# A change to a kernel

A Trainium2 kernel in raw Bass. Each change is traced through the code before it is run; then its result is given, and at the end why.

## The inputs

From the reference program:

~~~python
D_MODEL = 1024
BATCH = 1
SEQ = 256
DEPTH = 2
A_HEADS = 4
A_KEY_DIM = 128
A_VAL_DIM = 128
A_KEY_WIDTH = A_HEADS * A_KEY_DIM
A_WIDTH = A_HEADS * A_VAL_DIM
HGRN_CHUNK = 64
B_WIDTH = D_MODEL - A_WIDTH
B_BLOCKS = 8
B_BLOCK_DIM = B_WIDTH // B_BLOCKS
B_CONV = 4
RG_C = 8.0
C_HEADS = 16
C_HEAD_DIM = D_MODEL // C_HEADS
Q_BLOCK = 128
D_FF = 2816
FFN_CONV = 3
EPS = 1e-6
N_EVEN = (DEPTH + 1) // 2
N_ODD = DEPTH // 2
EVEN_SIZES = (A_KEY_WIDTH, A_KEY_WIDTH, A_WIDTH, A_WIDTH, B_WIDTH, B_WIDTH)
EVEN_IN = sum(EVEN_SIZES)
ODD_SIZES = (D_MODEL, D_MODEL, D_MODEL, C_HEADS)
ODD_IN = sum(ODD_SIZES)
CTX_LEN = 256
GRID_W = 64
NORM_EPS = 1e-6
HY_WIDTH = 1024
HY_SHORT = 3
HY_EMB = 33
HY_BANDS = (HY_EMB - 1) // 2
HY_HIDDEN = 64
HY_TARGET = 1e-2
HY_SHORT_DECAY_PCT = 0.3
HY_LONG_DECAY_PCT = 1.5
ATT_HEADS = 8
ATT_KV_HEADS = 2
HEAD_DIM = 128
ATT_WIDTH = ATT_HEADS * HEAD_DIM
ROPE_THETA = 10000.0
EVEN_MIX = HY_WIDTH + ATT_WIDTH
EVEN_IN_2 = sum(EVEN_SPLITS)
ML_V = 256
def setup_inputs(seed=0):
    out = dict(first_inputs(seed))
    for name, value in second_inputs(seed + 1).items():
        if name != "x":
            out[name + "_2"] = value
    return out
def setup_inputs(seed=0):
    import zlib
    import numpy as np
    out = dict(_drawn_inputs(seed))
    spreads = {}
    factors = {'hgrn_lb_logits': 8.0,
     'rg_ba': 8.0,
     'rg_bx': 8.0,
     'ffn_conv_b': 4.518,
     'b_mod_2': 2.692,
     'g_pre_2': 5.813,
     'g_post_2': 7.382,
     'e_conv_b_2': 8.0,
     'e_filt_freq_2': 8.0,
     'e_q_norm_2': 8.0,
     'e_k_norm_2': 8.0,
     'o_conv_b_2': 200.0,
     'o_head_norm_2': 139.481}
    for name, (base, spread) in spreads.items():
        noise = np.random.default_rng([zlib.crc32(name.encode()), seed]).standard_normal(out[name].shape)
        drawn = base * np.exp(spread * noise) if base else spread * noise
        out[name] = jnp.asarray(drawn.astype(out[name].dtype))
    for name, factor in factors.items():
        out[name] = (out[name] * factor).astype(out[name].dtype)
    return out
~~~

## The kernel

This version passes the check below. Parts that the changes do not touch are left out, as marked.

~~~python
from contextlib import ExitStack
import math
import numpy as np
import concourse.bass as bass
from concourse import mybir
F32 = mybir.dt.float32
F32R = mybir.dt.float32r
ALU = mybir.AluOpType
ACT = mybir.ActivationFunctionType
AXX = mybir.AxisListType.X
EPS = 1e-6
RAW = 4
# ... lines 13 to 23 left out
    at, out = 0, {}
# ... lines 25 to 31 left out
    at, out = 0, {}
# ... lines 33 to 39 left out
    def done(self, *name):
        self.n += 1
        self.mark(*name)
        return self.sem, 1
# ... lines 44 to 46 left out
    def at(self, *name):
        return self.sem, self.value.get(name, 0)
    def last(self):
        return self.sem, self.n
# ... lines 51 to 53 left out
        self.done, self.mark, self.last = signal.done, signal.mark, signal.last
    def wait_ge(self, sem, value):
        if value > self.waited.get(sem.name, 0):
            self.waited[sem.name] = value
            self.e.wait_ge(sem, value)
class Counting:
    def then_inc(self, sem, n):
        return self
# ... lines 62 to 66 left out
class Ring:
    def __init__(self, tiles):
        self.tiles, self.n, self.holder, self.place, self.freed, self.held = tiles, 0, {}, {}, {}, set()
    def take(self, eng, *name):
        while self.n % len(self.tiles) in self.held:
            self.n += 1
        i = self.n % len(self.tiles)
        self.n += 1
        if i in self.holder:
            for sem, value in self.freed.get(self.holder[i], {}).values():
                eng.wait_ge(sem, value)
        self.holder[i] = name
        self.place[name] = i
        return self.tiles[i]
# ... lines 81 to 84 left out
    def drop(self, *name):
        self.held.discard(self.place[name])
    def of(self, *name):
        return self.tiles[self.place.get(name, 0)]
    def free(self, eng, *name):
        self.freed.setdefault(name, {})[eng.mine.sem.name] = eng.last()
class Stream:
    def __init__(self):
        self.plan, self.split, self.first, self.last = [], [], {}, {}
# ... lines 94 to 103 left out
    def begin(self, *label):
        self.first[label] = len(self.plan) // TPC
    def end(self, *label):
        self.last[label] = (len(self.plan) - 1) // TPC
    def opens(self, *label):
        return self.first.get(label, 0)
# ... lines 110 to 132 left out
class Kernel:
    def __init__(self, nc, ctx, dram):
# ... lines 135 to 139 left out
        self.X, self.RH, self.RAWB = sb("X", 4, 1024), sb("RH", 16384, dt=F32R), sb("RAWB", RAW, TPC * 128)
# ... lines 141 to 144 left out
        self.SM, self.MODB, self.AR = sb("SM", 320), sb("MODB", 208), sb("AR", NA)
# ... lines 146 to 148 left out
        self.DVE, self.POOL = Signal(sem("dve_done")), Signal(sem("pool_done"))
# ... lines 150 to 164 left out
        self.ps = Ring([b[:, :] for b in self.PSUM])
        self.sq = Ring(tmp[0:3])
        self.vv, self.junk = Ring(tmp[4:5]), Ring(tmp[2:4])
        self.rb = Ring([t[:, :] for t in self.RB])
        self.shifted = Ring([t[:, 256 * i:256 * i + 256] for t in self.RB for i in range(2)])
        self.gained = Ring(tmp[0:2])
# ... lines 171 to 174 left out
        self.rings = [self.at2, self.dv2, self.ps, self.sq, self.vv, self.junk, self.rb, self.shifted, self.gained,
# ... lines 176 to 209 left out
def cast_to(k, act, c):
    while k.cast <= min(c, len(k.ws.split) - 1):
        i = k.cast
        if k.ws.split[i]:
            act.wait_ge(k.s_w[i % RAW], 16 * (i // RAW + 1))
            act.wait_ge(*k.PE.at("weights", before(k, i)))
            act.e.copy(k.WH[:, i % SPL, :], k.RAWB[:, i % RAW, :]).then_inc(*act.done("wh", i))
        k.cast += 1
# ... lines 218 to 236 left out
def three(pe, o, w, x, first, last):
    (wh, wl), (xh, xl) = w, x
    pe.e.matmul(o, wh, xh, start=first, stop=False)
# ... lines 240 to 270 left out
    k.ws.end(*label, 0)
def operand(hl, k0=0):
    return lambda i: (hl[0][:, k0 + i, :], hl[1][:, k0 + i, :])
def blocks(hl):
    return lambda i, n: tuple(v[:, i, n * 128:n * 128 + 128] for v in hl)
STAGES = ["even", "ffn0", "fox", "ffn1", "even2", "odd2"]
def stat(k, s, kind, tb):
    a = 5 * (((STAGES.index(s) % 2) * 2 + "op".index(kind)) * 4 + tb)
    return [k.NS[:, a + i:a + i + 1] for i in range(5)]
def half(h):
    return slice(512 * h, 512 * h + 512)
def squares_act(k, act, s, kind, tb, h, src):
# ... lines 283 to 288 stand in the diff
    dve.e.tensor_scalar(v, c0, 1.0 / 1024, EPS, ALU.mult, ALU.add).then_inc(*dve.done(s, kind, tb, "v"))
    dve.wait_ge(*dve.last())
    dve.e.tensor_scalar(w, v, -0.5, None, ALU.mult).then_inc(*dve.done())
# ... lines 292 to 304 stand in the diff
    dve.wait_ge(*k.ACT.at(s, kind, tb, "r0"))
    dve.e.tensor_scalar(w, w, r, r, ALU.mult, ALU.mult).then_inc(*dve.done())
    dve.wait_ge(*dve.last())
    dve.e.scalar_tensor_tensor(r, w, 1.5, r, ALU.add, ALU.mult).then_inc(*dve.done(s, kind, tb, "r"))
def gained_dve(k, dve, s, tb, h, src, gain):
    t = k.gained.take(dve, s, tb, h)
    dve.e.tensor_tensor(t, src, gain, ALU.mult).then_inc(*dve.done(s, "gained", tb, h))
def residual_dve(k, dve, s, tb, h):
    x = k.X[:, tb, half(h)]
    dve.wait_ge(*k.DVE.at(s, "o", tb, "r"))
    dve.wait_ge(*k.DVE.at(s, "gained", tb, h))
    dve.e.scalar_tensor_tensor(x, k.gained.of(s, tb, h), stat(k, s, "o", tb)[3], x, ALU.mult, ALU.add).then_inc(
        *dve.done(s, "x", tb, h))
    k.gained.free(dve, s, tb, h)
# ... lines 319 to 323 left out
def diagonal_dve(k, dve, s, tb, dg):
    dve.wait_ge(k.s_cs, 16)
    dve.wait_ge(*k.DVE.at(s, "p", tb, "r"))
    dve.e.tensor_scalar(dg, k.ident, stat(k, s, "p", tb)[3], None, ALU.mult).then_inc(*dve.done(s, "diag", "p", tb))
def turn_pe(k, pe, s, q, i, n, dg, take=True):
    b = k.ps.take(pe, s, "turned", q, i) if take else k.ps.of(s, "turned", q, i)
    pe.wait_ge(*k.DVE.at(s, "diag", "p", 2 * q + n))
    for j in range(2):
        c = 128 * (2 * i + j)
        t = pe.e.matmul(b[:, 256 * j + 128 * n:256 * j + 128 * n + 128], k.X[:, 2 * q + n, c:c + 128], dg, start=True, stop=True)
# ... lines 334 to 355 left out
    i, c = j // 2, 256 * (j % 2)
    x = k.shifted.take(dve, s, q, j)
    dve.wait_ge(*k.PE.at(s, "turned", q, i, 1))
    dve.e.tensor_scalar(x, k.ps.of(s, "turned", q, i)[:, c:c + 256], gain, shift, ALU.mult, ALU.add).then_inc(
        *dve.done(s, "shifted", q, j))
    if j % 2:
        k.ps.free(dve, s, "turned", q, i)
def low_of_whole(k, eng, s, q, j, hi, lo):
    eng.wait_ge(*k.ACT.at(s, "hh", q, j))
    eng.e.tensor_tensor(lo, k.shifted.of(s, q, j), hi.bitcast(F32), ALU.subtract).then_inc(*eng.done(s, "hl", q, j))
    k.shifted.free(eng, s, q, j)
def normed_ready(k, s, qs=(0,), low=None):
# ... lines 368 to 373 stand in the diff
    def opens(self, k):
        return k.ws.opens(self.t, *{"even": ("f", 0), "fox": ("fc",), "even2": ("x1", 0), "odd2": ("gate", 0)}.get(
            self.t, ("up", 0)))
    def high(self, j):
        return self.hh[0][:, j, 256 * self.q:256 * self.q + 256]
    def low(self, j):
        return self.hh[1][:, j, 256 * self.q:256 * self.q + 256]
def seam_act(k, act, m):
    first, second = 2 * m.q, 2 * m.q + 1
    def put_out(tb, h):
        act.wait_ge(*k.PE.at(m.s, "out", tb, h))
        squares_act(k, act, m.s, "o", tb, h, k.ps.of(m.s, "out", tb, h))
    def taken_in(tb, h):
        x_ready(k, act, m.s, tb, h)
        squares_act(k, act, m.t, "p", tb, h, k.X[:, tb, half(h)])
    if m.s:
        put_out(first, 0)
        put_out(first, 1)
        root_act(k, act, m.s, "o", first)
# ... lines 393 to 414 stand in the diff
                cast_to(k, act, m.opens(k) + 1)
def seam_dve(k, dve, m, gain=0, rows=None):
    first, second = 2 * m.q, 2 * m.q + 1
    def gained(tb, h):
        dve.wait_ge(*k.ACT.at(m.s, "o", tb, "ss", h))
        gained_dve(k, dve, m.s, tb, h, k.ps.of(m.s, "out", tb, h), rows[h] if rows else k.T[4 + h][:, :])
        k.ps.free(dve, m.s, "out", tb, h)
    if m.s:
        dve.wait_ge(k.s_gain, 32 * gain)
        mean_dve(k, dve, m.s, "o", first)
        gained(first, 0)
        gained(first, 1)
# ... lines 427 to 445 stand in the diff
        rest_to(k, dve, m.opens(k))
        for n, j in enumerate(TURNS):
            if m.shift:
                whole_dve(k, dve, m.t, m.q, j, m.gain(j), m.shift(j))
                if j % 3 != 2:
                    low_of_whole(k, dve, m.t, m.q, j, m.high(j), m.low(j))
            else:
# ... lines 453 to 466 stand in the diff
            for h in range(2):
                k.ps.hold(pe, s, "out", tb, h)
    late = []
    for i in ks:
        if i < kt - 3:
            k.ws.begin(s, "out", i)
            w, c = weights(k, pe, True, name, tile(i), 0, 8)
            k.ws.end(s, "out", i)
            for sem, value in ready(i):
                pe.wait_ge(sem, value)
            for tb in range(2):
                for h in range(2):
                    mm = three(pe, k.ps.of(s, "out", tb, h), lhs(i, tb), (w[0][:, half(h)], w[1][:, half(h)]), i == 0, False)
# ... lines 480 to 482 left out
    for tb in range(2 if late else 0):
        for h, i in [(h, i) for h in range(2) for i in late] if tb else [(h, i) for i in late for h in range(2)]:
            if (tb, h) == (0, 0):
                k.ws.begin(s, "out", i)
                w, c = weights(k, pe, True, name, tile(i), 0, 8)
                k.ws.end(s, "out", i)
                k.late[i] = w, c
                for sem, value in ready(i):
                    pe.wait_ge(sem, value)
            w, c = k.late[i]
            mm = three(pe, k.ps.of(s, "out", tb, h), lhs(i, tb), (w[0][:, half(h)], w[1][:, half(h)]), i == 0, i == kt - 1)
            if (tb, h) == (1, 1):
                mm.then_inc(*pe.done("weights", c))
            elif i == kt - 1:
# ... lines 497 to 503 stand in the diff
    for i in ks:
        split(k, eng, min(k.ws.chunk(s, "out", i) + 2, k.ws.chunk(s, "out")))
def rstd_act(k, act, s, N, n, loaded=False):
    r, b = k.rb.take(act, s, "r")[:, 0:N], k.ps.of(s, "ss")[:, 0:N]
    if not loaded:
        act.e.preload_act_table_set(LNEXP)
    act.wait_ge(*k.PE.at(s, "ss"))
    act.e.activation(r, b, ACT.Ln, bias=k.c_eps, scale=1.0 / n).then_inc(*act.done(s, "ln"))
    act.wait_ge(*act.last())
    act.e.activation(r, r, ACT.Exp, scale=-0.5).then_inc(*act.done(s, "r0"))
def rstd_dve(k, dve, s, N, n):
    v, r, b = k.vv.take(dve, s, "v")[:, 0:N], k.rb.of(s, "r")[:, 0:N], k.ps.of(s, "ss")[:, 0:N]
    dve.wait_ge(*k.ACT.at(s, "ln"))
    dve.e.tensor_scalar(v, b, 1.0 / n, EPS, ALU.mult, ALU.add).then_inc(*dve.done())
    k.ps.free(dve, s, "ss")
# ... lines 519 to 526 left out
def square_sum_pe(k, pe, s, nb, N):
    b = k.ps.take(pe, s, "ss")[:, 0:N]
# ... lines 529 to 533 left out
    pe.mark(s, "ss")
def mod_pe(k, pe, u):
    g, n = divmod(u, 4)
    l, c = divmod(4 * g, 24)
    b = k.ps.hold(pe, "mod", g) if n == 0 else k.ps.of("mod", g)
    pe.wait_ge(*k.DVE.at("silu"))
    for i in (2 * n, 2 * n + 1):
        for h in range(2):
            w, end = weights(k, pe, False, f"w_mod{l}", i, c + 2 * h, 2)
            r = 32 * (2 * (i % 2) + h)
            mm = pe.e.matmul(b[r:r + 32, 0:256], k.SCC[:, 2 * i:2 * i + 32], w, start=n == 0, stop=n == 3)
    mm.then_inc(*pe.done("weights", end))
    if n == 3:
        pe.mark("mod", g)
def mod_turn_pe(k, pe, g):
    pe.wait_ge(k.s_cs, 16)
    pe.wait_ge(*k.DVE.at("modrow", g))
    rows = k.modrow[g > 3]
    for f in range(2):
        mm = pe.e.matmul(k.ps.of("mod", g)[:, 256 + 4 * f:260 + 4 * f], rows.of(g)[:, 128 * f:128 * f + 128], k.c_sum4,
                         start=True, stop=True)
    mm.then_inc(*pe.done("modt", g))
    rows.free(pe, g)
    k.ps.drop("mod", g)
def mod_row_dve(k, dve, g):
    row = k.modrow[g > 3].take(dve, g)
    dve.wait_ge(*k.PE.at("mod", g))
    dve.e.tensor_copy(row, k.ps.of("mod", g)[:, 0:256]).then_inc(*dve.done("modrow", g))
def mod_turn_dve(k, dve, g):
    l, c = divmod(4 * g, 24)
    a = 48 * l
    def by_place(x):
        return x.rearrange("p (h f q) -> p f h q", h=2, f=2)
    dve.wait_ge(*k.PE.at("modt", g))
    dve.e.tensor_tensor(by_place(k.MODC[:, a + 2 * c:a + 2 * c + 8]),
                        k.ps.of("mod", g)[:, 256:264].rearrange("p (f h q) -> p f h q", h=2, f=2),
                        by_place(k.P("bmod", a + 2 * c, 8)), ALU.add).then_inc(*dve.done())
    k.ps.free(dve, "mod", g)
    if c == 12:
        dve.wait_ge(*dve.last())
        dve.e.scalar_tensor_tensor(k.MC[:, 32 * l:32 * l + 16], k.MODC[:, a + 16:a + 32], 1.0, k.P("gpre", 16 * l, 16),
                                   ALU.add, ALU.mult).then_inc(*dve.done("modulation", l))
    if c == 20:
        dve.wait_ge(*dve.last())
        dve.e.tensor_tensor(k.MC[:, 32 * l + 16:32 * l + 32], k.MODC[:, a + 32:a + 48], k.P("gpost", 16 * l, 16),
                            ALU.mult).then_inc(*dve.done("gates", l))
def mod_unit_pe(k, pe, u, first=False):
    mod_pe(k, pe, u)
    if u % 4 == 0 and not first:
        mod_turn_pe(k, pe, u // 4 - 1)
def mod_unit_dve(k, dve, u, first=False):
    if u % 4 == 0 and not first:
        mod_turn_dve(k, dve, u // 4 - 1)
    if u % 4 == 3:
        mod_row_dve(k, dve, u // 4)
# ... lines 589 to 597 left out
def gate_rows_act(k, act, l, q, dst):
    for h in range(2):
        act.wait_ge(*k.PE.at("gaterow", l, q, h))
        act.e.activation(dst[:, half(h)], k.ps.of("gaterow", l, q, h), ACT.Copy).then_inc(*act.done("gaterow", l, q))
# ... lines 602 to 605 left out
def seams(k):
    hh, hh2 = k.rview(8192, 8, 256), k.rview(0, 8, 512)
    def diag(*at):
# ... lines 609 to 615 left out
    return {"even": Seam(None, "even", gain(0), None, diag(4096, 5120), hh),
            "ffn0": Seam("even", "ffn0", gain(16), None, diag(8192, 9216), hh),
            "fox": Seam("ffn0", "fox", gain(32), None, diag(11392, 12416), hh),
            "ffn1": Seam("fox", "ffn1", gain(48), None, diag(8448, 9472), hh),
            "even2": Seam("ffn1", "even2", gain2(0, 0), shift(0, 0), diag(11392, 12416), hh2),
            "ctx": Seam(None, "even2", gain2(0, 1), shift(0, 1), diag(11392, 12416), hh2, 1),
            "odd2": [Seam("even2", "odd2", gain2(1, q), shift(1, q), diag(*((8192, 9216), (4096, 5120))[q]), hh2, q) for q in range(2)],
            "end": Seam("odd2", None, None)}
def gains_act(k, act, n):
    for h in range(2):
        act.e.dma_start(k.T[4 + h][:, :], k.gains[n, :, half(h)]).then_inc(k.s_gain, 16)
# ... lines 627 to 631 left out
class Even:
    def __init__(self, k):
# ... lines 634 to 642 left out
        self.R, self.I = (k.X[:, 2 + i, :].rearrange("p (j t) -> p j t", j=4) for i in range(2))
# ... lines 644 to 700 left out
    for kind in "fxq":
# ... lines 702 to 710 left out
    for kind in "gy":
# ... lines 712 to 716 left out
    for kind, n, p in EVEN_STEPS:
# ... lines 718 to 722 left out
def even_act(k, act):
# ... lines 724 to 733 left out
    def first(kind, h):
        cast_to(k, act, k.ws.chunk(s, kind, h) + 2)
# ... lines 736 to 746 left out
    for h in range(4):
        act_(L.F[:, h, :], first("f", h), ACT.Sigmoid).then_inc(*act.done(s, "f", h))
        k.ps.free(act, s, "f", h)
    for h in range(4):
        act_(L.XF[:, h, :], first("x", h), ACT.Identity, bias=k.P("rcb", h),
             scale=k.P("rcw", 12 + h)).then_inc(*act.done(s, "xf", h))
    for h in range(4):
        act_(L.Q[:, h, :], first("q", h), ACT.Sigmoid).then_inc(*act.done(s, "q", h))
# ... lines 755 to 764 left out
    for h in range(4):
        act_(L.G[:, h, :], first("g", h), ACT.Tanh, scale=0.5).then_inc(*act.done(s, "g", h))
# ... lines 767 to 774 left out
    for j in range(4):
        cast_to(k, act, k.ws.chunk(s, "y", j) + 2)
# ... lines 777 to 779 left out
    for j in range(4):
        act_(L.YG[:, j, :], first("y", j), ACT.Gelu_apprx_tanh).then_inc(*act.done(s, "gelu", j))
# ... lines 782 to 790 left out
    v0 = k.ws.opens(s, "v", 0)
    for j in range(4):
        cast_to(k, act, v0 + j + 1)
        act.wait_ge(*k.DVE.at(s, "rgout", j))
        act_(L.Y[0][:, 4 + j, :], L.I[:, j, :], ACT.Copy).then_inc(*act.done(s, "yh", 4 + j))
    cast_to(k, act, k.ws.chunk(s, "v", 0) + 2)
# ... lines 797 to 800 left out
    for kind, h, p in EVEN_STEPS:
        if kind == "out":
            out_ahead(k, act, s, [h], cast_to)
# ... lines 804 to 817 left out
    out_ahead(k, act, s, [5, 6, 7], cast_to)
    seam_act(k, act, seams(k)["ffn0"])
# ... lines 820 to 841 left out
def even_dve(k, dve):
# ... lines 843 to 935 left out
    v0 = k.ws.opens(s, "v", 0)
# ... lines 937 to 953 left out
    for kind, h, p in EVEN_STEPS:
# ... lines 955 to 983 left out
    seam_dve(k, dve, seams(k)["ffn0"], 1)
def even_pool(k, pool):
# ... lines 986 to 996 left out
    for h in range(4):
        causal(h)
    seam_pool(k, pool, seams(k)["ffn0"])
class Ffn:
    def __init__(self, k, l):
        self.s = f"ffn{l}"
        self.HH = k.rview(8192, 8, 256)
        self.hid = k.ring(self.s + "h", [tuple(k.RH[:, a + 256 * i:a + 256 * i + 256] for a in (12288, 13824))
                                         for i in range(6)])
        self.GV = k.ring(self.s, [k.view(9344 + 256 * i, 256) for i in range(8)])
        self.HE, self.FW, self.ZT = k.view(4096, 256)[0:64], k.view(4352, 128)[0:64], k.view(4480, 256)[0:64]
        self.HD, self.HK = k.view(4736, 256)[0:64], k.view(4992, 256)[0:64]
# ... lines 1009 to 1015 stand in the diff
    return j - 13 if l == 1 and 12 <= j <= 16 else None
def ffn_pe(k, pe, l):
    L = Ffn(k, l)
    s = L.s
    seam_pe(k, pe, seams(k)[s])
    ready = normed_ready(k, s)
    def down(*ks):
        out_pe(k, pe, s, f"ffn_down{l}", ks, 22, lambda i, tb: tuple(v[:, 128 * tb:128 * tb + 128] for v in L.hid.of(s, i)),
               lambda i: (k.ACT.at(s, "yh", i), k.DVE.at(s, "yl", i)))
        for i in ks:
            L.hid.free(pe, s, i)
    for j in range(22):
# ... lines 1028 to 1037 stand in the diff
            if n == 0:
                pe.wait_ge(k.s_fw, 32)
                pe.e.matmul(b, L.FW[:, 0:64], L.ZT, start=True, stop=True).then_inc(*pe.done("hidden", n))
            else:
                pe.wait_ge(*k.ACT.at("hidden", 0))
                pe.e.matmul(b, L.FW[:, 64:128], L.HE, start=True, stop=True).then_inc(*pe.done("hidden", n))
        if ffn_filter(l, j) is not None:
            filter_pe(k, pe, *FILTER_STEPS[ffn_filter(l, j)])
        if ffn_ctx(l, j) is not None and ffn_ctx(l, j) >= 0:
            m = seams(k)["ctx"]
            for n in range(2):
                turn_pe(k, pe, m.t, 1, ffn_ctx(l, j), n, m.diag[n], n == 0)
        if j >= FFN_LAG:
            down(j - FFN_LAG)
    down(*range(22 - FFN_LAG, 22))
def ffn_act(k, act, l):
# ... lines 1054 to 1057 left out
    act.wait_ge(*k.DVE.at(("even", "fox")[l], "x", 1, 1))
    gains_act(k, act, 2 * l + 1)
    for j, p in FFN_STEPS:
        if p == 0:
            for m in (j, j + 22):
                cast_to(k, act, k.ws.chunk(s, "up", m) + 2)
# ... lines 1064 to 1079 left out
            if j >= FFN_LAG:
                out_ahead(k, act, s, [j - FFN_LAG], cast_to)
# ... lines 1082 to 1089 left out
    out_ahead(k, act, s, range(22 - FFN_LAG, 22), cast_to)
    act.e.preload_act_table_set(LNEXP)
    seam_act(k, act, seams(k)[("fox", "even2")[l]])
def ctx_act(k, act):
    m = seams(k)["ctx"]
    act.e.preload_act_table_set(LNEXP)
    for n in range(2):
        act.wait_ge(k.s_x[2 + n], 16)
        for h in range(2):
            squares_act(k, act, m.t, "p", 2 + n, h, k.X[:, 2 + n, half(h)])
    for n in range(2):
        root_act(k, act, m.t, "p", 2 + n)
def ctx_dve(k, dve):
    m = seams(k)["ctx"]
    for n in range(2):
        mean_dve(k, dve, m.t, "p", 2 + n)
    for n in range(2):
        root_dve(k, dve, m.t, "p", 2 + n)
        diagonal_dve(k, dve, m.t, 2 + n, m.diag[n])
# ... lines 1109 to 1118 left out
    v.tensor_scalar(x, x, 3.1415925, -3.1415925, ALU.min, ALU.max).then_inc(*dve.done())
def ffn_dve(k, dve, l):
    L, v = Ffn(k, l), dve.e
    s = L.s
    for j, p in FFN_STEPS:
        if p == 0:
            for m in (j, j + 22):
                rest_to(k, dve, k.ws.chunk(s, "up", m) + 2)
                g, b = L.GV.of(s, m), k.ps.of(s, "up", m)
                dve.wait_ge(*k.ACT.at(s, "up", m))
                for d in (1, 2):
                    v.scalar_tensor_tensor(g[:, d:256], b[:, 0:256 - d], k.P("fcw", (l * 3 + 2 - d) * 44 + m), g[:, d:256],
                                           ALU.mult, ALU.add).then_inc(*dve.done(s, "up", m))
# ... lines 1132 to 1141 stand in the diff
                v.tensor_scalar(L.HD, k.ps.of("hidden", n)[0:64, 0:256], k.P("fb" + "12"[n])[0:64], k.P("ffr")[0:64],
                                ALU.add, ALU.mult).then_inc(*dve.done())
                k.ps.free(dve, "hidden", n)
                sine_range(k, dve, L.HD, L.HK)
                dve.mark("hidden", n)
            if ffn_filter(l, j) is not None:
                filter_dve(k, dve, *FILTER_STEPS[ffn_filter(l, j)])
            if ffn_ctx(l, j) == -1:
                ctx_dve(k, dve)
            elif ffn_ctx(l, j) is not None:
                m = seams(k)["ctx"]
                for i in (2 * ffn_ctx(l, j), 2 * ffn_ctx(l, j) + 1):
                    whole_dve(k, dve, m.t, 1, i, m.gain(i), m.shift(i))
# ... lines 1155 to 1162 left out
    m = seams(k)[("fox", "even2")[l]]
    seam_dve(k, dve, m, 2 * l + 2)
def ffn_pool(k, pool, l):
# ... lines 1166 to 1180 left out
    seam_pool(k, pool, seams(k)[("fox", "even2")[l]])
class Fox:
    def __init__(self, k):
# ... lines 1184 to 1187 left out
        self.QK = [[tuple(view(10496 + 1024 * i + 512 * n + 256 * par, 256) for n in range(2)) for par in range(2)]
                   for i in range(2)]
        self.PP = k.ring("fox", [view(4608 + 256 * i, 256) for i in range(6)])
        self.PT = [view(6144 + 384 * i, 384) for i in range(4)]
        self.YS = [view(7680 + 256 * i, 256) for i in range(3)]
        self.HH, self.Y = k.rview(8192, 8, 256), k.rview(12288, 8, 256)
FOX_STEPS = rounds([4] * 16)
HEAD_ROWS = [(slice(0, 64), 64, 96), (slice(64, 128), 0, 32)]
def stats(k, i):
    i %= 16
    return (k.SM[:, 64 + 4 * i + n:64 + 4 * i + n + 1] for n in range(3))
def fox_pe(k, pe):
    L, s = Fox(k), "fox"
# ... lines 1201 to 1206 stand in the diff
    for h, p in FOX_STEPS:
        j, par = h // 2, h % 2
        if p == 0 and par == 0:
            project(k, pe, (s, "qp", j), "odd_w_in", j, operand(L.HH), 256, ready)
            project(k, pe, (s, "kp", j), "odd_w_in", 8 + j, operand(L.HH), 256, ready)
        elif p == 1:
            Q, K = L.QK[j % 2][par]
            pe.wait_ge(*k.DVE.at(s, "q", j))
            pe.wait_ge(*k.ACT.at(s, "k", j))
            pe.wait_ge(k.s_sums[j % 2], 64 * (j // 2 + 1))
            for qb in range(2):
                end = 128 * (qb + 1)
                b = k.ps.take(pe, s, "S", h, qb)
# ... lines 1220 to 1244 left out
def fox_act(k, act):
    L, s, act_ = Fox(k), "fox", act.e.activation
    act.wait_ge(*k.DVE.at("ffn0", "x", 1, 1))
    gains_act(k, act, 2)
    cast_to(k, act, k.ws.chunk(s, "fc") + 2)
# ... lines 1250 to 1256 left out
    for c in range(2):
        cast_to(k, act, k.ws.chunk(s, "v", c, 0) + 2)
# ... lines 1259 to 1273 left out
    for h, p in FOX_STEPS:
        j, par = h // 2, h % 2
        if p == 0 and par == 0:
            cast_to(k, act, k.ws.chunk(s, "qp", j) + 2)
            cast_to(k, act, k.ws.chunk(s, "kp", j) + 2)
# ... lines 1279 to 1305 left out
    out_ahead(k, act, s, range(8), cast_to)
    act.e.preload_act_table_set(LNEXP)
    seam_act(k, act, seams(k)["ffn1"])
def fox_dve(k, dve):
    L, s, v = Fox(k), "fox", dve.e
    rest_to(k, dve, k.ws.chunk(s, "fc") + 2)
    def forget():
        dve.wait_ge(*k.ACT.at(s, "gate"))
        yield from log1p_exp_neg_abs(k, dve, L.C, L.La, L.Lb)
        dve.wait_ge(*dve.last())
        v.scalar_tensor_tensor(L.C, L.N, 0.0, L.C, ALU.min, ALU.subtract).then_inc(*dve.done())
        dve.wait_ge(*dve.last())
        v.tensor_tensor_scan(L.La, k.C("ones"), L.C, 0.0, ALU.mult, ALU.add).then_inc(*dve.done())
# ... lines 1319 to 1324 stand in the diff
        for n in range(4):
            rest_to(k, dve, c0 + 2 + n)
            next(slow, None)
    whole(slow)
    for h, p in FOX_STEPS:
        j, par = h // 2, h % 2
        if p == 0 and par == 0:
            rest_to(k, dve, k.ws.chunk(s, "qp", j) + 2)
            dve.wait_ge(*k.POOL.at(s, "ones"))
            dve.wait_ge(*k.PE.at(s, "qp", j))
            dve.wait_ge(*k.PE.at(s, "S", 2 * j - 3, 1))
            for n, (r, rk, rq) in enumerate(HEAD_ROWS):
# ... lines 1337 to 1361 left out
    seam_dve(k, dve, seams(k)["ffn1"], 3)
def fox_pool(k, pool):
    L, s = Fox(k), "fox"
# ... lines 1365 to 1387 left out
    seam_pool(k, pool, seams(k)["ffn1"])
# ... lines 1389 to 1417 left out
def filter_loads_act(k, act, c):
    L, L2 = Ffn(k, 1), Even2(k)
    if c == 0:
        act.wait_ge(*k.PE.at("fox", "out", 1, 1))
        act.wait_ge(*k.PE.at("ffn1", "turned", 0, 3, 1))
        act.e.dma_start(L.FW, k.fw[:, 0:128]).then_inc(k.s_fw, 16)
        act.e.dma_start(L.ZT, k.fw[:, 2176:2432]).then_inc(k.s_fw, 16)
    else:
        act.wait_ge(*k.PE.at("even2", "h", 0, 1, 1))
        act.wait_ge(*k.DVE.at("even2", "sides", 0, 1))
# ... lines 1428 to 1430 left out
def filter_pe(k, pe, c, p):
    L, s = Even2(k), "even2"
# ... lines 1433 to 1452 left out
def filter_act(k, act, c, p):
    L, s = Even2(k), "even2"
# ... lines 1455 to 1460 left out
def filter_dve(k, dve, c, p):
    L, s, v = Even2(k), "even2", dve.e
# ... lines 1463 to 1490 left out
def filter_pool(k, pool, c, p):
    L, s = Even2(k), "even2"
# ... lines 1493 to 1508 left out
        now, last, nxt, prv = d[:, :, 1:256], x[:, :, 0:255], d[:, :, 0:255], x[:, :, 1:256]
    else:
        now, last, nxt, prv = dst[:, 1:256], b[:, 0:255], dst[:, 0:255], b[:, 1:256]
# ... lines 1512 to 1515 left out
def gate_act(k, act, s, kind, j):
    cast_to(k, act, k.ws.chunk(s, kind, j) + 2)
    x = k.at2.take(act, s, kind, j)
    act.wait_ge(*k.PE.at(s, kind, j))
    act.e.activation(x, k.ps.of(s, kind, j), ACT.Tanh, scale=0.5).then_inc(*act.done(s, kind, j))
# ... lines 1521 to 1526 left out
    dve.wait_ge(*dve.last())
    v.scalar_tensor_tensor(src, x, 0.5, src, ALU.mult, ALU.mult).then_inc(*dve.done(s, kind, j, "gated"))
    k.at2.free(dve, s, kind, j)
def split_act(k, act, s, kind, j, hi, src, ready):
    act.wait_ge(*ready)
    act.e.activation(hi, src, ACT.Copy).then_inc(*act.done(s, kind, j, "yh"))
def split_dve(k, dve, s, kind, j, lo, src, hi):
    dve.wait_ge(*k.ACT.at(s, kind, j, "yh"))
    dve.e.tensor_tensor(lo, src, hi.bitcast(F32), ALU.subtract).then_inc(*dve.done(s, kind, j, "yl"))
def even2_pe(k, pe):
    L, s = Even2(k), "even2"
    seam_pe(k, pe, seams(k)[s])
    ready = normed_ready(k, s, (0, 1), lambda k, q, i: k.POOL if q == 1 or i % 3 == 2 else k.DVE)
# ... lines 1540 to 1549 stand in the diff
                b = k.ps.take(pe, s, "gt", q, c, tb)
                c0 = 256 * q + 128 * tb
                for jj in range(4):
                    pe.wait_ge(*k.DVE.at(s, "g", 4 * c + jj))
                    t = pe.e.transpose(b[:, 128 * jj:128 * jj + 128], L.G[:, 4 * c + jj, c0:c0 + 128], k.ident)
                t.then_inc(*pe.done(s, "gt", q, c, tb))
        elif p == 1:
            for tb in range(2):
                pe.wait_ge(*k.ACT.at(s, "gt", q, c, tb))
            g = L.GT.of(s, q, c)
            for fb in range(2):
                for part in range(2):
                    b = k.ps.take(pe, s, "u", q, c, fb, part)
# ... lines 1563 to 1578 left out
    for kind, i, p in ATT_STEPS:
        if kind in "kq" and p == 0:
            project(k, pe, (s, kind, i), "e_w_in", {"k": 40, "q": 32}[kind] + i, rhs, 512, ready)
        elif kind in "kq" and p == 1:
            square_sum_pe_at2(k, pe, (s, kind, i), 512)
        elif kind in "kq":
# ... lines 1585 to 1627 left out
    for h in range(2):
        project_tokens(k, pe, (s, "half", h), "e_w_out", 8, 4 * h, blocks(L.Y), 4, 512,
# ... lines 1630 to 1633 left out
    for j in range(8):
        project(k, pe, (s, "x0", j), "e_w_in", j, rhs, 512, ready)
        if j < 6:
            mod_unit_pe(k, pe, 32 + 2 * j, j == 0)
        project(k, pe, (s, "hg", j), "e_w_in", 24 + j, rhs, 512, ready)
        if j < 6:
            mod_unit_pe(k, pe, 33 + 2 * j)
    mod_turn_pe(k, pe, 10)
# ... lines 1642 to 1668 left out
def square_sum_pe_at2(k, pe, s, N):
    b = k.ps.take(pe, s, "ss")[:, 0:N]
    pe.wait_ge(*k.ACT.at(s, "sq"))
    pe.e.matmul(b, k.ones, k.at2.of(s, "sq")[:, 0:N], start=True, stop=True).then_inc(*pe.done(s, "ss"))
    k.at2.free(pe, s, "sq")
def even2_act(k, act):
    L, s, act_ = Even2(k), "even2", act.e.activation
    for j in range(8):
        cast_to(k, act, k.ws.chunk(s, "x1", j) + 2)
        x = k.sq.take(act, s, "x1", j)
        conv3_act(k, act, s, "x1", j, x, k.P("ecw", 24 + 8 + j), k.P("ecb", 8 + j))
        cast_to(k, act, k.ws.chunk(s, "cv", j) + 2)
# ... lines 1681 to 1691 left out
    for kind, i, p in ATT_STEPS:
        if kind in "kq" and p == 0:
            dst = (L.KR if kind == "k" else L.Q)[:, i, :]
            cast_to(k, act, k.ws.chunk(s, kind, i) + 2)
# ... lines 1696 to 1701 left out
        elif kind in "kq" and p == 1:
            rstd_act(k, act, (s, kind, i), 512, 128)
        elif kind == "v":
            cast_to(k, act, k.ws.chunk(s, "v", 0) + 2)
# ... lines 1706 to 1730 left out
    for h in range(2):
        tokens_ahead(k, act, (s, "half", h), cast_to)
        for n in range(4):
            act.wait_ge(*k.PE.at(s, "half", h, n))
            act_(L.MIX[:, n, half(h)], k.ps.of(s, "half", h, n), ACT.Copy).then_inc(*act.done(s, "half", h, n))
            k.ps.free(act, s, "half", h, n)
# ... lines 1737 to 1739 left out
    for j in range(8):
        cast_to(k, act, k.ws.chunk(s, "x0", j) + 2)
# ... lines 1742 to 1745 left out
    tokens_ahead(k, act, (s, "fin", 0), cast_to)
    cast_to(k, act, k.ws.chunk(s, "fin", 1, 0))
    act.e.preload_act_table_set(LNEXP)
    lat, ctx = seams(k)["odd2"]
    def mixed(tb, h):
        act.wait_ge(*k.DVE.at(s, "mix", tb, h))
        squares_act(k, act, s, "o", tb, h, L.MIX[:, tb, half(h)])
    def taken_in(tb, h):
        x_ready(k, act, s, tb, h)
        squares_act(k, act, "odd2", "p", tb, h, k.X[:, tb, half(h)])
    def high(m, j):
        high_act(k, act, m.t, m.q, j, m.high(j), m.gain(j), m.shift(j))
    for tb in LAST:
        mixed(tb, 0)
    mixed(LAST[0], 1)
    root_act(k, act, s, "o", LAST[0])
    for n, tb in enumerate(LAST):
        if n < 3:
            mixed(LAST[n + 1], 1)
            root_act(k, act, s, "o", LAST[n + 1])
        taken_in(tb, 0)
        taken_in(tb, 1)
        root_act(k, act, "odd2", "p", tb)
        m = (lat, ctx)[tb // 2]
        if n == 1:
            cast_to(k, act, m.opens(k))
        for i, j in enumerate(TURNS if n % 2 else ()):
            high(m, j)
            if n == 1 and i in (3, 7):
                cast_to(k, act, m.opens(k) + (1 if i == 3 else 2))
def tokens_ahead(k, eng, label, split):
    for c in range(k.ws.opens(*label, 0), k.ws.chunk(*label, 0) + 1):
        split(k, eng, c + 2)
def even2_dve(k, dve):
    L, s, v = Even2(k), "even2", dve.e
# ... lines 1781 to 1794 stand in the diff
            for fb in range(2):
                ur, ui = (k.ps.of(s, "u", q, c, fb, part) for part in range(2))
                hr, hi = L.HF[:, fb, cc], L.HF[:, 2 + fb, cc]
                a = L.SPC.take(dve, s, q, c, fb, 0)
                x = (L.C1 if fb else L.SPC).take(dve, s, q, c, fb, 1)
                y = k.dv2.take(dve, s, q, c, fb)
                dve.wait_ge(*k.PE.at(s, "u", q, c, fb, 0))
                v.tensor_tensor(a, ur, hr, ALU.mult).then_inc(*dve.done())
                dve.wait_ge(*k.PE.at(s, "u", q, c, fb, 1))
                v.tensor_tensor(y, ui, hi, ALU.mult).then_inc(*dve.done())
                dve.wait_ge(*dve.last())
                v.tensor_tensor(a, a, y, ALU.subtract).then_inc(*dve.done())
                v.tensor_tensor(x, ur, hi, ALU.mult).then_inc(*dve.done())
# ... lines 1808 to 1823 left out
    for kind, i, p in ATT_STEPS:
        if kind in "kq":
            dst = (L.KR if kind == "k" else L.Q)[:, i, :]
        if kind in "kq" and p == 0:
            rest_to(k, dve, k.ws.chunk(s, kind, i) + 2)
        elif kind in "kq" and p == 1:
# ... lines 1830 to 1835 left out
        elif kind in "kq":
# ... lines 1837 to 1878 left out
    for h in range(2):
        tokens_ahead(k, dve, (s, "half", h), rest_to)
    dve.wait_ge(*k.PE.at(s, "halved"))
    for j in range(8):
# ... lines 1883 to 1888 left out
        if j < 6:
            mod_unit_dve(k, dve, 32 + 2 * j, j == 0)
        gate_dve(k, dve, s, "hg", j, L.G[:, j, :])
        split_dve(k, dve, s, "hg", j, L.Y[1][:, j, :], L.G[:, j, :], L.Y[0][:, j, :])
        if j < 6:
            mod_unit_dve(k, dve, 33 + 2 * j)
    mod_turn_dve(k, dve, 10)
    tokens_ahead(k, dve, (s, "fin", 0), rest_to)
    def mix(tb, h):
        dve.wait_ge(*k.PE.at(s, "fin", h, tb))
        dve.wait_ge(*k.ACT.at(s, "half", h, tb))
        v.tensor_tensor(L.MIX[:, tb, half(h)], L.MIX[:, tb, half(h)], k.ps.of(s, "fin", h, tb), ALU.add).then_inc(
            *dve.done(s, "mix", tb, h))
        k.ps.free(dve, s, "fin", h, tb)
    def gained(tb, h):
        dve.wait_ge(*k.ACT.at(s, "o", tb, "ss", h))
        dve.wait_ge(*k.DVE.at(s, "mix", tb, h))
        v.tensor_tensor(L.MIX[:, tb, half(h)], L.MIX[:, tb, half(h)], L.GP[tb // 2][:, half(h)], ALU.mult).then_inc(
            *dve.done(s, "gained", tb, h))
    def residual(tb, h):
        x = k.X[:, tb, half(h)]
        dve.wait_ge(*k.DVE.at(s, "o", tb, "r"))
        dve.wait_ge(*k.DVE.at(s, "gained", tb, h))
        v.scalar_tensor_tensor(x, L.MIX[:, tb, half(h)], stat(k, s, "o", tb)[3], x, ALU.mult, ALU.add).then_inc(
            *dve.done(s, "x", tb, h))
    for tb in LAST:
# ... lines 1915 to 1918 left out
    for tb in LAST:
        gained(tb, 0)
    mix(LAST[0], 1)
    mean_dve(k, dve, s, "o", LAST[0])
    gained(LAST[0], 1)
    root_dve(k, dve, s, "o", LAST[0])
    for n, tb in enumerate(LAST):
        residual(tb, 0)
        residual(tb, 1)
        if n < 3:
            mix(LAST[n + 1], 1)
            mean_dve(k, dve, s, "o", LAST[n + 1])
            gained(LAST[n + 1], 1)
            root_dve(k, dve, s, "o", LAST[n + 1])
        mean_dve(k, dve, "odd2", "p", tb)
        root_dve(k, dve, "odd2", "p", tb)
        m = (lat, ctx)[tb // 2]
        diagonal_dve(k, dve, "odd2", tb, m.diag[tb % 2])
        if n == 1:
            rest_to(k, dve, m.opens(k))
        for i, j in enumerate(TURNS if n % 2 else ()):
# ... lines 1940 to 1942 left out
            if n == 1 and i in (3, 7):
                rest_to(k, dve, m.opens(k) + (1 if i == 3 else 2))
    mod_row_dve(k, dve, 11)
def even2_pool(k, pool):
    L, s = Even2(k), "even2"
# ... lines 1948 to 1952 left out
class Odd2:
    def __init__(self, k):
# ... lines 1955 to 1969 left out
        self.junk = k.ring("o2junk", [k.T[4][:, 256 * i:256 * i + 256] for i in range(2)])
# ... lines 1971 to 1991 left out
    for kind, h, m in EARLY:
# ... lines 1993 to 2006 left out
        for kind, h, m in EARLY:
# ... lines 2008 to 2012 left out
def odd2_pe(k, pe):
# ... lines 2014 to 2022 left out
    for u in range(44, 48):
        mod_pe(k, pe, u)
    seam_pe(k, pe, lat)
    early_rest_pe(k, pe, s, L.HH, normed_ready(k, s, (0,), low))
    k.ps.drop(s, "gate", 0)
    for p in range(2):
        if p == 1:
            mod_turn_pe(k, pe, 11)
# ... lines 2031 to 2068 left out
    for h, p in ODD2_STEPS:
        j = h // 2
        if p == 0:
# ... lines 2072 to 2074 left out
            else:
                k.ps.drop(s, "k", h)
# ... lines 2077 to 2107 left out
def odd2_act(k, act):
# ... lines 2109 to 2124 left out
    for p in range(2):
        cast_to(k, act, k.ws.chunk(s, "v", p, 0) + 2)
        values(p)
    def silu(kind, h, dst):
        cast_to(k, act, k.ws.chunk(s, kind, h) + 2)
# ... lines 2130 to 2137 left out
    def weights_of(h, d):
# ... lines 2139 to 2147 left out
        for n in range(2):
# ... lines 2149 to 2152 left out
            act.wait_ge(*k.DVE.at(s, "diag", h, d, n))
# ... lines 2154 to 2163 left out
    for h, p in ODD2_STEPS:
# ... lines 2165 to 2182 left out
        elif p == 2:
# ... lines 2184 to 2190 left out
            if h > 5:
                cast_to(k, act, k.ws.chunk(s, "oz"[n], j, 0))
        elif p == 4:
            kind = "oz"[n]
            cast_to(k, act, k.ws.chunk(s, kind, j, 0) + 3)
# ... lines 2196 to 2201 left out
        elif p == 6:
            if j < 2:
                cast_to(k, act, k.ws.chunk(s, "v", j + 2, 0) + 2)
            ss, v, w, r, c = norm_columns(k, j)
            for qb in range(2):
                for hh in range(2):
                    junk = L.junk.take(act, j, hh, qb)
                    act.wait_ge(*k.DVE.at(s, "ho", j, qb))
                    act_(junk, L.HS[j % 2][:, qb, 256 * hh:256 * hh + 256], ACT.Square, scale=0.5,
                         accum_out=ss[:, 2 * hh + qb:2 * hh + qb + 1]).then_inc(*act.done(s, "ss", j))
                    L.junk.free(act, j, hh, qb)
            if j == 3:
                cast_to(k, act, k.ws.chunk(s, "out", 3))
# ... lines 2215 to 2223 left out
    out_ahead(k, act, s, range(11), cast_to)
# ... lines 2225 to 2228 left out
    out_ahead(k, act, s, range(11, 16), cast_to)
    act.e.preload_act_table_set(LNEXP)
    seam_act(k, act, seams(k)["end"])
def odd2_dve(k, dve):
# ... lines 2233 to 2271 left out
    for p in range(2):
        c0 = k.ws.opens(s, "v", p, 0)
        for n in range(4):
            rest_to(k, dve, c0 + n + 2)
            if (p, n) == (0, 3):
                mod_turn_dve(k, dve, 11)
# ... lines 2278 to 2288 left out
    def weights_of(h, d):
# ... lines 2290 to 2292 left out
        for n in range(2):
            dg, c = slice(128 * n, 128 * n + 128), 8 * (4 * d + n) + h
            v.scalar_tensor_tensor(W[:, n, dg], nm[:, dg], L.AC[:, c:c + 1], k.C("trib" if d else "trif"), ALU.add,
                                   ALU.add).then_inc(*dve.done(s, "diag", h, d, n))
# ... lines 2297 to 2320 left out
    for h, p in ODD2_STEPS:
# ... lines 2322 to 2355 left out
        elif p == 6:
# ... lines 2357 to 2364 left out
            ss, va, w, r, c = norm_columns(k, j)
            dve.wait_ge(*k.ACT.at(s, "ss", j))
            v.tensor_scalar(va, ss, 1.0 / 256, None, ALU.mult).then_inc(*dve.done(s, "v", j))
            v.tensor_scalar(w, ss, 1.0 / 256, EPS, ALU.mult, ALU.add).then_inc(*dve.done(s, "w", j))
# ... lines 2369 to 2395 left out
    seam_dve(k, dve, seams(k)["end"], 0, [L.GP[:, half(h)] for h in range(2)])
# ... lines 2397 to 2437 left out
def sp_program(k, e):
    sp = Engine(e, Signal(k.s_out))
    n1 = k.COFF["cols"][0] + 8
    for c in range(len(k.ws.split)):
        if c == 0:
            for i in range(2):
                e.dma_start(k.X[:, i, :], k.x[i]).then_inc(k.s_x[i], 16)
# ... lines 2445 to 2450 left out
        if c == 40:
            sp.wait_ge(*k.DVE.at("even", "yl", 7))
            for i in range(2):
                e.dma_start(k.X[:, 2 + i, :], k.ctx[i]).then_inc(k.s_x[2 + i], 16)
# ... lines 2455 to 2462 left out
    for tb in range(2):
        for h in range(2):
            x_ready(k, sp, "odd2", tb, h)
            e.dma_start(k.out[tb, :, half(h)], k.X[:, tb, half(h)]).then_inc(k.s_out, 16)
# ... lines 2467 to 2492 left out
def constants():
# ... lines 2494 to 2519 left out
    for s in range(2):
        for half in range(2):
            cols[32 * half + s::64, 4 + 2 * half + s] = 1
# ... lines 2523 to 2617 left out
~~~

## The check

Each version is built for the chip and then run in the instruction-level simulator with its race detector on. The run must end, and the outputs must be finite and agree with the reference within bounds. A version can fail by a data race, a semaphore race, a deadlock, NaN or inf, wrong values, a read of memory that it has not written, or a refusal by the build. The simulator fills memory that was never written with NaN and refuses most reads of bytes that still belong to an earlier tile.

## Change 1, to the kernel above

~~~diff
--- before.py
+++ after.py
@@ -283,6 +283,15 @@
     junk = k.junk.take(act, s, kind, tb, h)
     act.e.activation(junk, src, ACT.Square, accum_out=stat(k, s, kind, tb)[h]).then_inc(*act.done(s, kind, tb, "ss", h))
     k.junk.free(act, s, kind, tb, h)
+def squares_dve(k, dve, s, tb):
+    x = k.X[:, tb, half(1)]
+    junk = k.gained.take(dve, s, "p", tb)
+    dve.wait_ge(*dve.last())
+    dve.e.tensor_tensor_reduce(junk, x, x, 1.0, 0.0, ALU.mult, ALU.add, stat(k, s, "p", tb)[1]).then_inc(
+        *dve.done(s, "p", tb, "ss", 1))
+    k.gained.free(dve, s, "p", tb)
+def summed(k, s, kind, tb):
+    return (k.DVE if s in SEAM_GROUP and kind == "p" and tb < 2 else k.ACT).at(s, kind, tb, "ss", 1)
 def mean_dve(k, dve, s, kind, tb):
     c0, c1, v, r, w = stat(k, s, kind, tb)
     dve.wait_ge(*k.ACT.at(s, kind, tb, "ss", 0))
@@ -292,13 +301,13 @@
 def root_act(k, act, s, kind, tb):
     c0, c1, v, r, w = stat(k, s, kind, tb)
     act.wait_ge(*k.DVE.at(s, kind, tb, "v"))
-    act.wait_ge(*k.ACT.at(s, kind, tb, "ss", 1))
+    act.wait_ge(*summed(k, s, kind, tb))
     act.e.activation(r, c1, ACT.Ln, bias=v, scale=1.0 / 1024).then_inc(*act.done())
     act.wait_ge(*act.last())
     act.e.activation(r, r, ACT.Exp, scale=-0.5).then_inc(*act.done(s, kind, tb, "r0"))
 def root_dve(k, dve, s, kind, tb):
     c0, c1, v, r, w = stat(k, s, kind, tb)
-    dve.wait_ge(*k.ACT.at(s, kind, tb, "ss", 1))
+    dve.wait_ge(*summed(k, s, kind, tb))
     dve.wait_ge(*dve.last())
     dve.e.scalar_tensor_tensor(w, c1, -0.5 / 1024, w, ALU.mult, ALU.add).then_inc(*dve.done())
     dve.wait_ge(*dve.last())
@@ -368,6 +377,7 @@
     return lambda i: [w for q in qs for w in (k.ACT.at(s, "hh", q, i), (low(k, q, i) if low else k.DVE).at(s, "hl", q, i))]
 TURNS = [0, 2, 4, 6, 1, 3, 5, 7]
 LAST = [2, 3, 0, 1]
+SEAM_GROUP = {"ffn0": 0, "fox": 2, "ffn1": 3, "even2": 4}
 class Seam:
     def __init__(self, s, t, gain, shift=None, diag=None, hh=None, q=0):
         self.s, self.t, self.gain, self.shift, self.diag, self.hh, self.q = s, t, gain, shift, diag, hh, q
@@ -393,22 +403,19 @@
         put_out(second, 0)
         if m.t:
             taken_in(first, 0)
+            root_act(k, act, m.t, "p", first)
         put_out(second, 1)
         root_act(k, act, m.s, "o", second)
         if m.t:
-            taken_in(first, 1)
-            root_act(k, act, m.t, "p", first)
-            cast_to(k, act, m.opens(k))
+            taken_in(second, 0)
+            root_act(k, act, m.t, "p", second)
     else:
-        taken_in(first, 0)
-        taken_in(first, 1)
-        root_act(k, act, m.t, "p", first)
+        for tb in (first, second):
+            taken_in(tb, 0)
+            taken_in(tb, 1)
+            root_act(k, act, m.t, "p", tb)
     if m.t:
-        taken_in(second, 0)
-        taken_in(second, 1)
-        root_act(k, act, m.t, "p", second)
-        if not m.s:
-            cast_to(k, act, m.opens(k))
+        cast_to(k, act, m.opens(k))
         for n, j in enumerate(TURNS):
             high_act(k, act, m.t, m.q, j, m.high(j), m.gain(j), m.shift and m.shift(j))
             if n == 3:
@@ -427,19 +434,26 @@
         root_dve(k, dve, m.s, "o", first)
         residual_dve(k, dve, m.s, first, 0)
         residual_dve(k, dve, m.s, first, 1)
+        if m.t:
+            squares_dve(k, dve, m.t, first)
         mean_dve(k, dve, m.s, "o", second)
+        if m.t:
+            mean_dve(k, dve, m.t, "p", first)
         gained(second, 0)
         if m.t:
-            mean_dve(k, dve, m.t, "p", first)
+            root_dve(k, dve, m.t, "p", first)
+            diagonal_dve(k, dve, m.t, first, m.diag[0])
         gained(second, 1)
         root_dve(k, dve, m.s, "o", second)
         residual_dve(k, dve, m.s, second, 0)
         residual_dve(k, dve, m.s, second, 1)
-    if m.t:
-        if not m.s:
-            mean_dve(k, dve, m.t, "p", first)
+        if m.t:
+            squares_dve(k, dve, m.t, second)
+    elif m.t:
+        mean_dve(k, dve, m.t, "p", first)
         root_dve(k, dve, m.t, "p", first)
         diagonal_dve(k, dve, m.t, first, m.diag[0])
+    if m.t:
         mean_dve(k, dve, m.t, "p", second)
         root_dve(k, dve, m.t, "p", second)
         diagonal_dve(k, dve, m.t, second, m.diag[1])
@@ -453,14 +467,23 @@
                 low_dve(k, dve, m.t, m.q, j, m.high(j), m.low(j), m.gain(j))
             if n == 3:
                 rest_to(k, dve, m.opens(k) + 1)
+        if m.s and m.t in SEAM_GROUP:
+            mod_row_dve(k, dve, SEAM_GROUP[m.t])
 def seam_pool(k, pool, m):
     for j in TURNS:
         if m.shift and j % 3 == 2:
             low_of_whole(k, pool, m.t, m.q, j, m.high(j), m.low(j))
 def seam_pe(k, pe, m):
+    if m.s and m.t in SEAM_GROUP:
+        g = SEAM_GROUP[m.t]
+        for u in range(4 * g, 4 * g + 4):
+            mod_pe(k, pe, u)
     for n in range(2):
         for i in range(4):
             turn_pe(k, pe, m.t, m.q, i, n, m.diag[n], n == 0)
+    if m.s and m.t in SEAM_GROUP:
+        for h in range(2):
+            k.ps.drop(m.s, "out", 1, h)
 def out_pe(k, pe, s, name, ks, kt, lhs, ready, tile=lambda i: i):
     if ks[0] == 0:
         for tb in range(2):
@@ -497,7 +520,8 @@
                 mm.then_inc(*pe.done())
             if i == kt - 1:
                 pe.mark(s, "out", tb, h)
-                k.ps.drop(s, "out", tb, h)
+                if tb == 0:
+                    k.ps.drop(s, "out", tb, h)
     if late:
         k.ws.end(s, "out")
 def out_ahead(k, eng, s, ks, split):
@@ -1009,7 +1033,7 @@
 FFN_STEPS = rounds([3] * 22)
 FFN_LAG = 3
 def ffn_mod(l, j):
-    return j - 1 if l == 0 and 1 <= j <= 17 else None
+    return j + 3 if l == 0 and 1 <= j <= 5 else None
 def ffn_filter(l, j):
     return j - 5 if l == 1 and 5 <= j <= 20 else None
 def ffn_ctx(l, j):
@@ -1028,10 +1052,12 @@
         for m in (j, j + 22):
             project(k, pe, (s, "up", m), f"ffn_up{l}", m, operand(L.HH), 256, ready)
         u = ffn_mod(l, j)
-        if u == 16:
-            mod_turn_pe(k, pe, 3)
+        if j == 0:
+            mod_turn_pe(k, pe, SEAM_GROUP[s])
+        elif u == 8:
+            mod_turn_pe(k, pe, 1)
         elif u is not None:
-            mod_unit_pe(k, pe, u, u == 0)
+            mod_unit_pe(k, pe, u, u == 4)
         if l == 1 and j in (1, 3):
             n = j // 2
             b = k.ps.take(pe, "hidden", n)[0:64, 0:256]
@@ -1132,10 +1158,12 @@
                     dve.wait_ge(*dve.last())
                 k.ps.free(dve, s, "up", m)
             u = ffn_mod(l, j)
-            if u == 16:
-                mod_turn_dve(k, dve, 3)
+            if j == 0:
+                mod_turn_dve(k, dve, SEAM_GROUP[s])
+            elif u == 8:
+                mod_turn_dve(k, dve, 1)
             elif u is not None:
-                mod_unit_dve(k, dve, u, u == 0)
+                mod_unit_dve(k, dve, u, u == 4)
             if l == 1 and j in (1, 3):
                 n = j // 2
                 dve.wait_ge(*k.PE.at("hidden", n))
@@ -1201,6 +1229,7 @@
     seam_pe(k, pe, seams(k)[s])
     ready = normed_ready(k, s)
     project(k, pe, (s, "fc"), "odd_w_in", 24, operand(L.HH), 256, ready)
+    mod_turn_pe(k, pe, SEAM_GROUP[s])
     for c in range(2):
         project_tokens(k, pe, (s, "v", c), "odd_w_in", 8, 16 + 4 * c, blocks(L.HH), 2, 512, ready)
     pe.wait_ge(k.s_cs2, 16)
@@ -1319,6 +1348,7 @@
         yield
         dve.wait_ge(*dve.last())
         v.tensor_scalar(L.Lb, L.La, -1.0, None, ALU.mult).then_inc(*dve.done(s, "sums"))
+    mod_turn_dve(k, dve, SEAM_GROUP[s])
     slow = forget()
     for c in range(2):
         c0 = k.ws.opens(s, "v", c, 0)
@@ -1540,10 +1570,15 @@
     rhs = operand(L.HH)
     for j in range(8):
         project(k, pe, (s, "x1", j), "e_w_in", 8 + j, rhs, 512, ready)
-        mod_unit_pe(k, pe, 16 + 2 * j, j == 0)
+        if j == 0:
+            mod_turn_pe(k, pe, SEAM_GROUP[s])
+        elif j < 7:
+            mod_unit_pe(k, pe, 18 + 2 * j, j == 1)
+        else:
+            mod_turn_pe(k, pe, 7)
         project(k, pe, (s, "cv", j), "e_w_in", 16 + j, rhs, 512, ready)
-        mod_unit_pe(k, pe, 17 + 2 * j)
-    mod_turn_pe(k, pe, 7)
+        if 0 < j < 7:
+            mod_unit_pe(k, pe, 19 + 2 * j)
     for q, c, p in SPEC_STEPS:
         if p == 0:
             for tb in range(2):
@@ -1781,14 +1816,19 @@
     for j in range(8):
         rest_to(k, dve, k.ws.chunk(s, "x1", j) + 2)
         conv3_dve(k, dve, s, "x1", j, k.sq.of(s, "x1", j), k.P("ecw", 8 + j), k.P("ecw", 48 + 8 + j))
-        mod_unit_dve(k, dve, 16 + 2 * j, j == 0)
+        if j == 0:
+            mod_turn_dve(k, dve, SEAM_GROUP[s])
+        elif j < 7:
+            mod_unit_dve(k, dve, 18 + 2 * j, j == 1)
+        else:
+            mod_turn_dve(k, dve, 7)
         rest_to(k, dve, k.ws.chunk(s, "cv", j) + 2)
         conv3_dve(k, dve, s, "cv", j, L.G[:, j, :], k.P("ecw", 16 + j), k.P("ecw", 48 + 16 + j))
         dve.wait_ge(*dve.last())
         v.tensor_tensor(L.G[:, j, :], L.G[:, j, :], k.sq.of(s, "x1", j), ALU.mult).then_inc(*dve.done(s, "g", j))
         k.sq.free(dve, s, "x1", j)
-        mod_unit_dve(k, dve, 17 + 2 * j)
-    mod_turn_dve(k, dve, 7)
+        if 0 < j < 7:
+            mod_unit_dve(k, dve, 19 + 2 * j)
     for q, c, p in SPEC_STEPS:
         if p == 1:
             cc = slice(512 * c, 512 * c + 512)
~~~

### Trace

1. Hunks in order.
 - `squares_dve` and `summed` are new: DVE squares X half 1 into a `gained` tile and sums into stat column 1.
 - `root_act` and `root_dve` wait on `summed`.
 - `SEAM_GROUP` maps ffn0:0, fox:2, ffn1:3, even2:4.
 - `seam_act` drops `taken_in(tb, 1)` where `m.s` is set and moves `root_act` and `cast_to`.
 - `seam_dve` is reordered, with a `mod_row_dve` at its end.
 - `seam_pe` runs four `mod_pe` units before the turns and drops the "out" banks of tb 1 after them; `out_pe` drops only tb 0.
 - `ffn_mod`, the FFN loops, fox and even2 renumber the units and turns.

2. Does every mod group run exactly once, with its row and turn?
 - ffn0 seam: units 0..3, row 0 at the end of `seam_dve`, turn 0 at j=0.
 - ffn0 j=1..5 gives u=4..8. u=4 has first=True, so no turn. u=7 gives row 1. u=8 takes the branch `mod_turn_pe(k, pe, 1)`, so unit 8 is not run there.
 - fox seam: units 8..11, row 2, turn 2 after "fc". ffn1 seam: 12..15, row 3, turn 3 at j=0.
 - even2 seam: 16..19, row 4, turn 4 at j=0. Then j=1 gives 20 and 21, j=3 gives 24 (turn 5) and 25, j=5 gives 28 (turn 6), j=6 gives 30 and 31 (row 7), and j=7 gives turn 7.
 - Groups 8 to 11 are untouched. PE and DVE use the same indices. The coverage is complete.

3. Are the derived columns ready? Turn 3 has c=12 and reads MODC 16:32, written by groups 2 and 3; group 2 was turned in fox, and `dve.wait_ge(*dve.last())` precedes the read. Group 5 has c=20 and reads 32:48, from groups 4 and 5. Modulation 0 is now made at ffn1 j=0, before the context turns (j=13..16) and the even2 seam.

4. Can `pe.wait_ge(*k.DVE.at("silu"))` in the ffn0 seam hang? The old first unit was in ffn0 j=1. The printed `ffn_dve` goes straight into its loop, and the lines before j=1 make no silu. The mark therefore comes from `even_dve`, whose last call is `seam_dve`, so it precedes the seam.

5. Wait cycle in the reordered seam?
 - ACT: squares of out first 0 and 1, root o first, squares second 0, taken_in(first,0), root p first, squares second 1, root o second, taken_in(second,0), root p second.
 - DVE: residual first 0 and 1, squares p first, mean o second (needs ss 0 of second), mean p first (needs p ss 0), gained(second,0), root p first (needs r0), diagonal, gained(second,1).
 - ACT's root p first needs v and the DVE sum; both stand before DVE's `root_dve`. gained(second,1) needs ACT's second,1, which follows r0. No edge turns back.

6. Does `squares_dve` read finished data?
 - It stands after `residual_dve(..., 1)` and executes `dve.wait_ge(*dve.last())`, which covers that residual. The Trainium skill's VectorE page says that queue order alone leaves a same-engine read-after-write unsafe, so this wait matters.
 - The sum goes to stat(...)[1] under ("p", tb, "ss", 1) on DVE. `summed` selects DVE for the four targets at tb<2. Context tb 2 and 3, "even", "odd2" and all kind "o" still select ACT, where the ACT calls remain.
 - Operands are SBUF on all partitions, so both inputs start in one quadrant.

7. `gained` has two tiles. Takes: (first,0) tile 0, (first,1) tile 1, squares first tile 0, (second,0) tile 1, (second,1) tile 0, squares second tile 1. Each prior holder has a `free` recorded after its residual or square, and `take` waits on it. The names (t,"p",tb) and (s,tb,h) do not coincide. Could `sq`, also on tmp[0:3], collide? In even2 ACT's first `sq.take` write is for x1, whose convolution rests on PE's x1 product, and that needs DVE lows issued after the square; `low_of_whole` waits on ACT's high, and its completion count on the DVE semaphore passes the square's.

8. PSUM banks. `self.ps` has one tile per bank; with eight, after out the held set is (1,0), (1,1), then "mod": three. Five remain and the turns take four distinct ones. A bank that was out(0,h) is freed by DVE's gained(first,h), which needs no turn. Holding tb 1 keeps a first turn off a bank whose free lies after the first diagonal. In ffn0 j=3..5, four outs plus mod 1 leave three, as in the old overlap with mod held.

9. odd2's out tb 1 is never dropped, since the "end" seam has no `seam_pe`. Nothing later in that program takes a bank. If a counting pass precedes, `held` must be reset; those lines are left out, so this stays open.

10. Turn reads: PE waits for diag first, and DVE issued that after residual first 0 and 1 with waits between, so X first is whole. Diag 0 is now written before PE's out (1,1) need end. That product reads lhs and weights; ffn's hid and fox's Y are in RH. The `diag` body is left out.

11. Weight stream. Mod chunks are not split. `m.opens` follows them; its raw slot needs the first of the mod units done, and PE runs these without waiting on the seam's casts. `cast_to` skips unsplit chunks. SP's `if c == 40` waits on even's yl 7, produced by `even_dve` before the seam. Even's 24 input column tiles and 8 out tiles come first, and an early wait could only matter inside even, whose stream is unchanged.

12. Mod rows: PE's turn waits "modrow" g, made at the end of `seam_dve`; the DVE turn waits "modt". In fox `mod_turn_pe` follows fc and DVE's turn follows `rest_to(fc + 2)`, with no backward wait. The tiles of `k.modrow` are defined in left-out lines. Rows 2, 3 and 4 now live in other stages than before, so an overlay with fox, ffn1 or even2 data cannot be excluded.

13. Turn writes columns 256:264 with start=True into the mod bank. That clears bits and not data, per the Trainium skill's PSUM page, and the row copy is already waited for.

14. Forecast: no printed line fails. The riskiest new access is the DVE square of X half 1, closed by its `dve.last()` wait and by `summed`. The remaining doubts are the place of the mod rows (a race) and the reset of `held`. A pass is the more likely result.

Verdict before the run: it passes the check (chance of passing: 70 in 100).

### Result

The version passed the check. It also gave the right result on a Trainium2 chip.

## Why change 1 passed

A near version read memory that it had not written, or went out of bounds:

~~~text
RuntimeError: Attempt to read data for sbuf tensor MODB (id: 22) accessed memory that's partially uninitialized
~~~

From that version to this one:

~~~diff
--- before.py
+++ after.py
@@ -378,5 +378,5 @@
 TURNS = [0, 2, 4, 6, 1, 3, 5, 7]
 LAST = [2, 3, 0, 1]
-SEAM_GROUP = {"ffn0": 0, "fox": 1, "ffn1": 2, "even2": 4}
+SEAM_GROUP = {"ffn0": 0, "fox": 2, "ffn1": 3, "even2": 4}
 class Seam:
     def __init__(self, s, t, gain, shift=None, diag=None, hh=None, q=0):
@@ -1034,5 +1034,5 @@
 FFN_LAG = 3
 def ffn_mod(l, j):
-    return j + 11 if l == 0 and 1 <= j <= 5 else None
+    return j + 3 if l == 0 and 1 <= j <= 5 else None
 def ffn_filter(l, j):
     return j - 5 if l == 1 and 5 <= j <= 20 else None
@@ -1055,8 +1055,8 @@
         if j == 0:
             mod_turn_pe(k, pe, SEAM_GROUP[s])
-        elif u == 16:
-            mod_turn_pe(k, pe, 3)
+        elif u == 8:
+            mod_turn_pe(k, pe, 1)
         elif u is not None:
-            mod_unit_pe(k, pe, u, u == 12)
+            mod_unit_pe(k, pe, u, u == 4)
         if l == 1 and j in (1, 3):
             n = j // 2
@@ -1161,8 +1161,8 @@
             if j == 0:
                 mod_turn_dve(k, dve, SEAM_GROUP[s])
-            elif u == 16:
-                mod_turn_dve(k, dve, 3)
+            elif u == 8:
+                mod_turn_dve(k, dve, 1)
             elif u is not None:
-                mod_unit_dve(k, dve, u, u == 12)
+                mod_unit_dve(k, dve, u, u == 4)
             if l == 1 and j in (1, 3):
                 n = j // 2
~~~

The change scatters the modulation groups over seams and loops, so their order could most easily have broken. `mod_turn_dve` fills eight MODC columns per group. When `c == 12`, which is g=3 for layer 0, it also reads `k.MODC[:, a + 16:a + 32]`: columns 16:24 come from group 2, 24:32 from group 3. Group 2 must be turned first.

`SEAM_GROUP = {"ffn0": 0, "fox": 2, "ffn1": 3, "even2": 4}` with `return j + 3` gives turns 0, 1, 2, 3, 4. `dve.wait_ge(*dve.last())` orders the read after the last addition.

The near version mapped fox to 1 and ffn1 to 2, and `return j + 11` made units 12 to 15 in ffn0, with `mod_turn_dve(k, dve, 3)` at u=16. Its turns ran 0, 3, 1, 2, so columns 16:24 were still unwritten at turn 3. The message says a read of MODB was "partially uninitialized", which fits half the range missing. That MODC lies in MODB is likely; the line is left out. The rule comes from the code, and the refusal of unwritten bytes from the stated check.

The next `c == 12` or `c == 20` readers also have their writers first: group 4 before 5. The DVE squares are closed by `dve.last()` and `summed`.

The trace in hindsight. Step 3 decided it: it named "reads MODC 16:32, written by groups 2 and 3" and found group 2 turned in fox before turn 3 in ffn1. The near version broke exactly that order. Step 2's recount of units, rows and turns also holds.



Steps 4, 9, 10, 11 and 12 rested partly on left-out lines: the silu mark, the reset of `held`, the `diag` body, the yl 7 mark, and the tiles of `k.modrow`. The pass shows no failure from these in the run made. Step 12 listed rows 2, 3 and 4; row 0 moved as well, into the end of `even_dve`, and the same doubt covered it.

To carry over. When a change moves numbered groups of work to other stages, list the new order of turns and check each branch that reads several groups' columns, such as `c == 12` and `c == 20`, for a writer of every column before it.
